# Last layer's expert retrieval split between the dense table stream (192 tokens) and a row gather (64 tokens)

A Trainium2 kernel in Tile, reviewed for correctness before it was run.

## The reference

~~~python
import math
import jax
import jax.numpy as jnp
from jax import lax
import numpy as np
D_MODEL = 1024
BATCH = 1
SEQ = 256
DEPTH = 2
GRID_W = 64
CTX_LEN = 256
DN_HEADS = 4
DN_HEAD_DIM = D_MODEL // 8
DN_WIDTH = DN_HEADS * DN_HEAD_DIM
POOL_WINDOWS = (2, 4, 8, 16)
POOL_GROUPS = len(POOL_WINDOWS)
POOL_WIDTH = D_MODEL // 4
POOL_GROUP_DIM = POOL_WIDTH // POOL_GROUPS
FNET_GROUPS = 4
FNET_WIDTH = D_MODEL - DN_WIDTH - POOL_WIDTH
FNET_GROUP_DIM = FNET_WIDTH // FNET_GROUPS
CONV_WIDTH = 4
CHUNK = 64
COL_QKV = 3 * DN_WIDTH
COL_BETA = COL_QKV + 2 * DN_HEADS
COL_ALPHA = COL_BETA + 2 * DN_HEADS
COL_Z = COL_ALPHA + DN_WIDTH
COL_POOL = COL_Z + POOL_WIDTH
COL_FNET = COL_POOL + FNET_WIDTH
IN_WIDTH = COL_FNET
PEER_HEADS = 8
N_KEYS = 128
N_EXPERTS = N_KEYS * N_KEYS
PEER_TOPK = 16
PEER_KEY_DIM = 256
PEER_KEY_HALF = PEER_KEY_DIM // 2
PEER_BLOCK = 128
N_MOD = 6
RMS_EPS = 1e-6
L2_EPS = 1e-6
kernel_name = 'hybrid_deltanet_pool_fnet_peer_dit'
def _rmsnorm(x, w):
    xf = x.astype(jnp.float32)
    y = xf * lax.rsqrt(jnp.mean(xf * xf, axis=-1, keepdims=True) + RMS_EPS)
    return (y * w.astype(jnp.float32)).astype(x.dtype)
def _l2norm(x):
    return x * lax.rsqrt(jnp.sum(x * x, axis=-1, keepdims=True) + L2_EPS)
def _modulate(h, shift, scale):
    return h * (1 + scale) + shift
def _short_conv(x, w):
    left = CONV_WIDTH // 2
    right = CONV_WIDTH - 1 - left
    return lax.conv_general_dilated(x, w[:, None, :].astype(x.dtype), window_strides=(1,),
                                    padding=[(left, right)],
                                    dimension_numbers=('NWC', 'WIO', 'NWC'),
                                    feature_group_count=x.shape[-1])
def _delta_prep(p_qkv, p_beta, p_alpha, conv_w, a_log, dt_bias):
    b, l, _ = p_qkv.shape
    qkv = jax.nn.silu(_short_conv(p_qkv, conv_w)).astype(jnp.float32)
    qkv = qkv.reshape(b, l, 3, DN_HEADS, DN_HEAD_DIM).transpose(2, 0, 3, 1, 4)
    q = _l2norm(qkv[0]) * (DN_HEAD_DIM ** -0.5)
    k = _l2norm(qkv[1])
    v = qkv[2]
    beta = jax.nn.sigmoid(p_beta.astype(jnp.float32)).reshape(b, l, 2, DN_HEADS).transpose(2, 0, 3, 1)
    a = p_alpha.astype(jnp.float32).reshape(b, l, 2, DN_HEADS).transpose(2, 0, 3, 1)
    g = -jnp.exp(a_log.astype(jnp.float32))[:, None, :, None] * jax.nn.softplus(
        a + dt_bias.astype(jnp.float32)[:, None, :, None])
    return q, k, v, g, beta
def _gated_delta_chunked(q, k, v, g, beta, s0):
    b, h, l, _ = q.shape
    dv = v.shape[-1]
    n = l // CHUNK
    q, k, v = (t.reshape(b, h, n, CHUNK, t.shape[-1]) for t in (q, k, v))
    g = jnp.cumsum(g.reshape(b, h, n, CHUNK), axis=-1)
    beta = beta.reshape(b, h, n, CHUNK)
    incl = jnp.tril(jnp.ones((CHUNK, CHUNK), dtype=bool))
    strict = jnp.tril(jnp.ones((CHUNK, CHUNK), dtype=bool), -1)
    decay = jnp.exp(jnp.where(incl, g[..., :, None] - g[..., None, :], -jnp.inf))
    k_beta = k * beta[..., None]
    lower = jnp.where(strict, jnp.einsum('bhnid,bhnjd->bhnij', k_beta, k) * decay, 0.0)
    a_mat = jnp.eye(CHUNK, dtype=jnp.float32) + lower
    rhs = jnp.concatenate([v * beta[..., None], k_beta * jnp.exp(g)[..., None]], axis=-1)
    sol = lax.linalg.triangular_solve(a_mat, rhs, left_side=True, lower=True, unit_diagonal=True)
    u, w = sol[..., :dv], sol[..., dv:]
    intra = jnp.where(incl, jnp.einsum('bhnid,bhnjd->bhnij', q, k) * decay, 0.0)
    q_decay = q * jnp.exp(g)[..., None]
    k_tail = k * jnp.exp(g[..., -1:] - g)[..., None]
    chunk_decay = jnp.exp(g[..., -1])
    xs = tuple(jnp.moveaxis(t, 2, 0) for t in (q_decay, k_tail, u, w, intra, chunk_decay))
    def step(s, inp):
        qd, kt, uc, wc, ac, dc = inp
        v_new = uc - jnp.einsum('bhcd,bhde->bhce', wc, s)
        o = jnp.einsum('bhcd,bhde->bhce', qd, s) + jnp.einsum('bhcj,bhje->bhce', ac, v_new)
        s = s * dc[..., None, None] + jnp.einsum('bhcd,bhce->bhde', kt, v_new)
        return s, o
    s_fin, o = lax.scan(step, s0, xs)
    return jnp.moveaxis(o, 0, 2).reshape(b, h, l, dv), s_fin
def _rev(t, on):
    return jnp.flip(t, axis=2) if on else t
def _bidir_delta(lat, ctx):
    ql, kl, vl, gl, bl = lat
    qc, kc, vc, gc, bc = ctx
    s0 = jnp.zeros((ql.shape[0], DN_HEADS, DN_HEAD_DIM, DN_HEAD_DIM), jnp.float32)
    o_lat = 0.0
    o_ctx = 0.0
    for d in range(2):
        rv = d == 1
        oc, sc = _gated_delta_chunked(_rev(qc, rv), _rev(kc, rv), _rev(vc, rv),
                                      _rev(gc[d], rv), _rev(bc[d], rv), s0)
        ol, _ = _gated_delta_chunked(_rev(ql, rv), _rev(kl, rv), _rev(vl, rv),
                                     _rev(gl[d], rv), _rev(bl[d], rv), sc)
        o_lat = o_lat + _rev(ol, rv)
        o_ctx = o_ctx + _rev(oc, rv)
    return o_lat, o_ctx
def _dn_output(o, zg, dn_norm_w):
    b, h, l, dh = o.shape
    o = o.transpose(0, 2, 1, 3)
    o = o * lax.rsqrt(jnp.mean(o * o, axis=-1, keepdims=True) + RMS_EPS) * dn_norm_w.astype(jnp.float32)
    o = o * jax.nn.silu(zg.astype(jnp.float32)).reshape(b, l, h, dh)
    return o.reshape(b, l, DN_WIDTH).astype(zg.dtype)
def _centred_window_mean(x, window):
    s_len = x.shape[2]
    cs = jnp.cumsum(x, axis=2)
    cs = jnp.concatenate([jnp.zeros_like(cs[:, :, :1]), cs], axis=2)
    pos = jnp.arange(s_len)
    lo = jnp.clip(pos - window // 2, 0, s_len)
    hi = jnp.clip(pos + window - window // 2, 0, s_len)
    total = jnp.take(cs, hi, axis=2) - jnp.take(cs, lo, axis=2)
    return total / (hi - lo).astype(x.dtype)[:, None]
def _pool_mix(p, w_pool, pool_scale, rows):
    b, l, _ = p.shape
    pg = p.astype(jnp.float32).reshape(b, rows, l // rows, POOL_GROUPS, POOL_GROUP_DIM)
    y = jnp.stack([_centred_window_mean(pg[..., i, :], w) - pg[..., i, :]
                   for i, w in enumerate(POOL_WINDOWS)], axis=-2)
    y = jnp.einsum('brsgc,gcd->brsgd', y, w_pool.astype(jnp.float32))
    return (y.reshape(b, l, POOL_WIDTH) * pool_scale.astype(jnp.float32)).astype(p.dtype)
def _fourier_mix(p, w_fnet):
    b, l, _ = p.shape
    pg = p.astype(jnp.float32).reshape(b, l, FNET_GROUPS, FNET_GROUP_DIM)
    y = jnp.fft.fft2(pg, axes=(1, 3), norm='ortho').real
    y = jnp.einsum('blgc,gcd->blgd', y, w_fnet.astype(jnp.float32))
    return y.reshape(b, l, FNET_WIDTH).astype(p.dtype)
def _mixer_out(p, o_dn, rows, dn_norm_w, w_pool, pool_scale, w_fnet, w_out):
    dn = _dn_output(o_dn, p[..., COL_ALPHA:COL_Z], dn_norm_w)
    pool = _pool_mix(p[..., COL_Z:COL_POOL], w_pool, pool_scale, rows)
    fnet = _fourier_mix(p[..., COL_POOL:COL_FNET], w_fnet)
    return jnp.concatenate([dn, pool, fnet], axis=-1) @ w_out
def _peer(h, w_query, sub_keys, expert_u, expert_v):
    t, d = h.shape
    q = (h @ w_query).astype(jnp.float32).reshape(t, PEER_HEADS, 2, PEER_KEY_HALF)
    scores = jnp.einsum('thpc,hpnc->thpn', q, sub_keys.astype(jnp.float32))
    s_top, i_top = lax.top_k(scores, PEER_TOPK)
    cand = s_top[:, :, 0, :, None] + s_top[:, :, 1, None, :]
    cand_idx = i_top[:, :, 0, :, None] * N_KEYS + i_top[:, :, 1, None, :]
    best, pos = lax.top_k(cand.reshape(t, PEER_HEADS, PEER_TOPK * PEER_TOPK), PEER_TOPK)
    idx = jnp.take_along_axis(cand_idx.reshape(t, PEER_HEADS, PEER_TOPK * PEER_TOPK), pos, axis=-1)
    gate = jax.nn.softmax(best, axis=-1)
    n_blk = t // PEER_BLOCK
    def retrieve(args):
        hb, ib, gb = args
        act = jax.nn.gelu(jnp.einsum('td,thkd->thk', hb, expert_u[ib]).astype(jnp.float32),
                          approximate=False)
        wgt = (gb * act).astype(hb.dtype)
        return jnp.einsum('thk,thkd->td', wgt, expert_v[ib])
    out = lax.map(retrieve, (h.reshape(n_blk, PEER_BLOCK, d),
                             idx.reshape(n_blk, PEER_BLOCK, PEER_HEADS, PEER_TOPK),
                             gate.reshape(n_blk, PEER_BLOCK, PEER_HEADS, PEER_TOPK)))
    return out.reshape(t, d)
def _layer(x, z, c, c_ctx, rows, update_ctx, w_mod, b_mod, norm1_w, norm2_w, w_in, conv_w,
           a_log, dt_bias, dn_norm_w, w_pool, pool_scale, w_fnet, w_out, w_query, sub_keys,
           expert_u, expert_v):
    b, l, d = x.shape
    m = z.shape[1]
    xs1, xc1, xg1, xs2, xc2, xg2 = jnp.split((jax.nn.silu(c) @ w_mod + b_mod)[:, None, :], N_MOD, axis=-1)
    zs1, zc1, zg1, zs2, zc2, zg2 = jnp.split(jax.nn.silu(c_ctx) @ w_mod + b_mod, N_MOD, axis=-1)
    px = _modulate(_rmsnorm(x, norm1_w), xs1, xc1) @ w_in
    pz = _modulate(_rmsnorm(z, norm1_w), zs1, zc1) @ (w_in if update_ctx else w_in[:, :COL_ALPHA])
    lat = _delta_prep(px[..., :COL_QKV], px[..., COL_QKV:COL_BETA], px[..., COL_BETA:COL_ALPHA],
                      conv_w, a_log, dt_bias)
    ctx_in = _delta_prep(pz[..., :COL_QKV], pz[..., COL_QKV:COL_BETA], pz[..., COL_BETA:COL_ALPHA],
                         conv_w, a_log, dt_bias)
    o_lat, o_ctx = _bidir_delta(lat, ctx_in)
    x = x + xg1 * _mixer_out(px, o_lat, rows, dn_norm_w, w_pool, pool_scale, w_fnet, w_out)
    if update_ctx:
        z = z + zg1 * _mixer_out(pz, o_ctx, 1, dn_norm_w, w_pool, pool_scale, w_fnet, w_out)
    hx = _modulate(_rmsnorm(x, norm2_w), xs2, xc2)
    x = x + xg2 * _peer(hx.reshape(b * l, d), w_query, sub_keys, expert_u, expert_v).reshape(b, l, d)
    if update_ctx:
        hz = _modulate(_rmsnorm(z, norm2_w), zs2, zc2)
        z = z + zg2 * _peer(hz.reshape(b * m, d), w_query, sub_keys, expert_u, expert_v).reshape(b, m, d)
    return x, z
def setup_inputs(seed: int = 0) -> dict:
    key = jax.random.key(seed)
    ks = jax.random.split(key, 24)
    d = D_MODEL
    def nrm(k, shape, scale):
        return jax.random.normal(k, shape, jnp.float32) * scale
    dt = jnp.exp(jax.random.uniform(ks[9], (DEPTH, 2, DN_HEADS), jnp.float32,
                                    minval=math.log(1e-3), maxval=math.log(1e-1)))
    return {
        'x': nrm(ks[0], (BATCH, SEQ, d), 1.0),
        'c': nrm(ks[1], (BATCH, d), 1.0),
        'ctx': nrm(ks[2], (BATCH, CTX_LEN, d), 1.0),
        'c_ctx': nrm(ks[3], (d,), 1.0),
        'w_mod': nrm(ks[4], (DEPTH, d, N_MOD * d), 0.5 * d ** -0.5),
        'b_mod': nrm(ks[5], (DEPTH, N_MOD * d), 0.02),
        'norm1_w': 1.0 + nrm(ks[6], (DEPTH, d), 0.02),
        'norm2_w': 1.0 + nrm(ks[7], (DEPTH, d), 0.02),
        'w_in': nrm(ks[8], (DEPTH, d, IN_WIDTH), d ** -0.5),
        'conv_w': nrm(ks[10], (DEPTH, CONV_WIDTH, COL_QKV), CONV_WIDTH ** -0.5),
        'a_log': jnp.log(jax.random.uniform(ks[11], (DEPTH, 2, DN_HEADS), jnp.float32, minval=1.0, maxval=16.0)),
        'dt_bias': dt + jnp.log(-jnp.expm1(-dt)),
        'dn_norm_w': 1.0 + nrm(ks[12], (DEPTH, DN_HEAD_DIM), 0.02),
        'w_pool': nrm(ks[13], (DEPTH, POOL_GROUPS, POOL_GROUP_DIM, POOL_GROUP_DIM), POOL_GROUP_DIM ** -0.5),
        'pool_scale': 1.0 + nrm(ks[14], (DEPTH, POOL_WIDTH), 0.1),
        'w_fnet': nrm(ks[15], (DEPTH, FNET_GROUPS, FNET_GROUP_DIM, FNET_GROUP_DIM), FNET_GROUP_DIM ** -0.5),
        'w_out': nrm(ks[16], (DEPTH, d, d), d ** -0.5),
        'w_query': nrm(ks[17], (DEPTH, d, PEER_HEADS * PEER_KEY_DIM), d ** -0.5),
        'sub_keys': nrm(ks[18], (DEPTH, PEER_HEADS, 2, N_KEYS, PEER_KEY_HALF), PEER_KEY_HALF ** -0.5),
        'expert_u': nrm(ks[19], (DEPTH, N_EXPERTS, d), d ** -0.5),
        'expert_v': nrm(ks[20], (DEPTH, N_EXPERTS, d), PEER_HEADS ** -0.5),
        'final_norm_w': 1.0 + nrm(ks[21], (d,), 0.02),
    }
def reference(x, c, ctx, c_ctx, w_mod, b_mod, norm1_w, norm2_w, w_in, conv_w, a_log, dt_bias,
              dn_norm_w, w_pool, pool_scale, w_fnet, w_out, w_query, sub_keys, expert_u, expert_v,
              final_norm_w):
    rows = x.shape[1] // GRID_W
    z = ctx
    for i in range(DEPTH):
        x, z = _layer(x, z, c, c_ctx, rows, i < DEPTH - 1, w_mod[i], b_mod[i], norm1_w[i], norm2_w[i],
                      w_in[i], conv_w[i], a_log[i], dt_bias[i], dn_norm_w[i], w_pool[i], pool_scale[i],
                      w_fnet[i], w_out[i], w_query[i], sub_keys[i], expert_u[i], expert_v[i])
    return _rmsnorm(x, final_norm_w)
_drawn_inputs = setup_inputs
def setup_inputs(seed=0):
    import zlib
    import numpy as np
    out = dict(_drawn_inputs(seed))
    spreads = {}
    factors = {'ctx': 3.07,
     'c_ctx': 4.297,
     'norm1_w': 5.262,
     'norm2_w': 34.901,
     'dn_norm_w': 8.0,
     'pool_scale': 2.756,
     'final_norm_w': 7.648}
    for name, (base, spread) in spreads.items():
        noise = np.random.default_rng([zlib.crc32(name.encode()), seed]).standard_normal(out[name].shape)
        drawn = base * np.exp(spread * noise) if base else spread * noise
        out[name] = jnp.asarray(drawn.astype(out[name].dtype))
    for name, factor in factors.items():
        out[name] = (out[name] * factor).astype(out[name].dtype)
    return out
~~~

## The kernel before

This version passed the check below.

Parts that the change does not touch are left out, as marked.

~~~python
from contextlib import ExitStack, contextmanager
import numpy as np
import concourse.bass as bass
import concourse.tile as tile
from concourse import mybir
F32 = mybir.dt.float32
F32R = mybir.dt.float32r
BF = mybir.dt.bfloat16
I32 = mybir.dt.int32
U32 = mybir.dt.uint32
AF = mybir.ActivationFunctionType
OP = mybir.AluOpType
AX = mybir.AxisListType
PS = bass.MemoryType.PSUM
D, T, KT, NB = 1024, 256, 8, 2
HEADS, TOPK, NKEYS = 8, 16, 128
NEXP = NKEYS * NKEYS
EPS = 1e-6
BIG = 1.0e30
WINDOWS = (2, 4, 8, 16)
CTX, LAT = 0, 1
LEVELS = (1, 2, 4, 8, 16, 32)
def _constants():
    c = {}
    c["ident"] = np.eye(128, dtype=np.float32)
    i = np.arange(128)
    same = (i[:, None] // 64) == (i[None, :] // 64)
# ... lines 28 to 36 left out
    lv = np.zeros((128, 2, 6, 128), np.float32)
    for n, s in enumerate(LEVELS):
        grp = (a // (2 * s)) == (b // (2 * s))
        lv[:, 0, n] = grp & ((a // s) % 2 == 1) & ((b // s) % 2 == 0)
# ... lines 41 to 54 left out
    def band(length):
        out = np.zeros((len(WINDOWS), T, T))
        for g, w in enumerate(WINDOWS):
            for r in range(T // length):
                for p in range(length):
                    lo, hi = max(p - w // 2, 0), min(p + w - w // 2, length)
                    out[g, r * length + lo : r * length + hi, r * length + p] += 1.0 / (hi - lo)
            out[g] -= np.eye(T)
        return out.reshape(len(WINDOWS), NB, 128, T).transpose(2, 1, 0, 3).astype(np.float32)
# ... lines 64 to 66 left out
    c["iota"] = np.tile(np.arange(128, dtype=np.float32)[None], (128, 1))
    return c
def _tiles(w, width):
    deep = 2048 // width
    n = w.shape[1]
    w = w.reshape(KT // deep, deep, 128, n // width, width).transpose(2, 3, 0, 1, 4)
    return np.ascontiguousarray(w.reshape(128, n // width, KT // deep, 2048))
def _columns(v):
    v = v.reshape(*v.shape[:-1], -1, 128)
    return np.ascontiguousarray(np.moveaxis(v, -1, 0))
def _layout(i):
    a = _constants()
    depth = i["w_in"].shape[0]
    a["x"] = i["x"][0]
    a["ctx"] = i["ctx"][0]
    cv = np.stack([_columns(i["c_ctx"]), _columns(i["c"][0])], 2)
    a["cvec"] = np.concatenate([cv, np.zeros((128, KT, 30), cv.dtype)], 2)
    a["bmod"] = _columns(i["b_mod"])
    a["norm"] = np.stack([_columns(i["norm1_w"]), _columns(i["norm2_w"])], 1)
    a["convw"] = np.ascontiguousarray(
        i["conv_w"].reshape(depth, 4, 12, 128).transpose(3, 0, 2, 1)
    )
    a["gates"] = np.stack([i["a_log"].reshape(depth, 8), i["dt_bias"].reshape(depth, 8)], 1)
    a["dnw"] = i["dn_norm_w"]
    a["psc"] = _columns(i["pool_scale"])
    def paired(w):
        out = np.zeros((128, depth, 2, 128), w.dtype)
        for p in range(2):
            out[:64, :, p, :64] = w[:, 2 * p].transpose(1, 0, 2)
            out[64:, :, p, 64:] = w[:, 2 * p + 1].transpose(1, 0, 2)
        return out
    a["wpool"] = paired(i["w_pool"])
    a["wfnet"] = paired(i["w_fnet"])
    a["fnw"] = i["final_norm_w"][None]
    for l in range(depth):
        a[f"wmod{l}"] = _tiles(i["w_mod"][l], 512)
        w = i["w_in"][l]
        a[f"win{l}"] = _tiles(w[:, :1536], 256)
        a[f"wba{l}"] = np.ascontiguousarray(w[:, 1536:1552].reshape(KT, 128, 16).transpose(1, 0, 2))
        a[f"wrest{l}"] = _tiles(w[:, 1552:], 512)
        a[f"wout{l}"] = _tiles(i["w_out"][l], 512)
        a[f"wq{l}"] = _tiles(i["w_query"][l], 256)
        k = i["sub_keys"][l].reshape(16, 128, 128)
        a[f"keys{l}"] = np.ascontiguousarray(k.transpose(2, 0, 1))
        if l < depth - 1:
            a[f"u{l}"], a[f"v{l}"] = i["expert_u"][l], i["expert_v"][l]
            a[f"uv{l}"] = np.concatenate([i["expert_u"][l], i["expert_v"][l]], 1)
        u = i["expert_u"][l].reshape(NKEYS, NKEYS, KT, 128).transpose(0, 3, 2, 1).reshape(NKEYS, 128, D)
        a[f"tab{l}"] = np.concatenate([u, i["expert_v"][l].reshape(NKEYS, 128, D)], 2)
    return {k: np.ascontiguousarray(v) for k, v in a.items()}
def _emit(tc, a, out, dbg=None, until=None):
    with ExitStack() as st:
        _body(st, tc, a, out, dbg, until)
def _body(st, tc, a, out, dbg, until):
    nc = tc.nc
    pe, dve, act, pool = nc.tensor, nc.vector, nc.scalar, nc.gpsimd
    depth = 2
    def mk(name, bufs, space=None):
        kw = {"space": space} if space is not None else {}
        return st.enter_context(tc.tile_pool(name=name, bufs=bufs, **kw))
    cp = mk("const", 1)
    wp = mk("weights", 2)
    rp = mk("rot", 2)
    dr = mk("dram", 1, bass.MemoryType.DRAM)
    pp = mk("ps", 1, PS)
    n_names = [0]
    def nm(s):
        n_names[0] += 1
        return f"{s}_{n_names[0]}"
    def const(name, src=None):
        src = a[name] if src is None else src
        t = cp.tile(list(src.shape), F32, tag=name, name=name)
        nc.sync.dma_start(t, src)
        return t
    BANKS = {"pj0": 1, "pj1": 1, "c0": 1, "c1": 1, "c2": 1, "po": 2, "s": 1}
    SB = 2
    KV = 114
    KVC = 2
    roles = {"ring": None, "split": None, "lo": "pool", "sb": 2, "wb": 1}
    @contextmanager
    def using(**kw):
        old = dict(roles)
        roles.update(kw)
        yield
        roles.clear()
        roles.update(old)
    turns = [0]
    class Stage:
        def __init__(self, name, side="left"):
            self.cm = tc.tile_pool(name=nm(name), bufs=1, side=side)
            self.pool = self.cm.__enter__()
        def __call__(self, tag, shape, bufs=1, dt=F32):
            return self.pool.tile(shape, dt, tag=tag, bufs=bufs, name=nm(tag))
        def close(self):
            self.cm.__exit__(None, None, None)
    def bank(shape, tag):
        tag = roles.get(tag, tag)
        tag = "s" if tag == "vb" else tag
        if tag == "pj":
            turns[0] += 1
            tag = f"pj{turns[0] % 2}"
        return pp.tile(shape, F32, tag=tag, bufs=BANKS[tag], name=nm(tag))
    def dump(key, t):
        if dbg is not None and key in dbg:
            nc.sync.dma_start(dbg[key], t)
    def to_rows(src, offset, n):
        return bass.AP(tensor=src.tensor, offset=src.offset + offset, ap=[[0, 128], [1, n]])
    cvec = const("cvec")
    ident = const("ident")
    bmod = const("bmod")
    norm = const("norm")
    X = {(LAT, b): cp.tile([128, D], F32, tag=f"x{b}", name=f"x{b}") for b in range(NB)}
# ... lines 179 to 181 left out
    def pool_tt(out, x, y, op):
        pool.tensor_tensor(out, x, y, op=op)
    def rsqrt(x, n, tag=""):
        y = rp.tile([128, 8], F32, tag="rs_y" + tag, name=nm("rsy"))[:, :n]
        t = rp.tile([128, 8], F32, tag="rs_t" + tag, name=nm("rst"))[:, :n]
        dve.tensor_scalar(t.bitcast(U32), x.bitcast(U32), 1, None, op0=OP.logical_shift_right)
        dve.tensor_scalar(y.bitcast(I32), t.bitcast(I32), -1.0, float(0x5F3759DF), op0=OP.mult, op1=OP.add)
        for _ in range(3):
            dve.tensor_tensor(t, y, y, OP.mult)
            dve.scalar_tensor_tensor(t, t, -0.5, x, op0=OP.mult, op1=OP.mult)
            dve.scalar_tensor_tensor(y, t, 1.5, y, op0=OP.add, op1=OP.mult)
        return y
    def two_parts(x, hi, lo):
        act.copy(hi, x)
        (pool_tt if roles["lo"] == "pool" else dve.tensor_tensor)(lo, x, hi.bitcast(F32), op=OP.subtract)
        return hi, lo
    def product(out, x, y, start, stop):
        pairs = [(x[0], y[0])] if len(x) == 1 else [(x[0], y[0]), (x[0], y[1]), (x[1], y[0])]
        for i, (u, v) in enumerate(pairs):
            pe.matmul(out, u, v, start=start and i == 0, stop=stop and i == len(pairs) - 1)
    def wtile(name, *index):
        ws = []
        ring, split = roles["ring"], roles["split"]
        for i in range(2):
            w = ring(f"w{i}", [128, 1024], roles["wb"]) if ring else wp.tile([128, 1024], F32, tag=f"w{i}", name=nm("w"))
            nc.sync.dma_start(w, a[name][(slice(None), *index)][:, i * 1024 : i * 1024 + 1024])
            ws.append(two_parts(w, *(split(f"{n}{i}", [128, 1024], roles["sb"], F32R) for n in "hl")) if split else (w,))
        def row(k, width):
            half, o = divmod(k * width, 1024)
            return [w[:, o : o + width] for w in ws[half]]
        return row
    mods = [cp.tile([128, 6, KT, 2], F32, tag=f"mod{l}", name=f"mod{l}") for l in range(depth)]
    def modulation(l, vecs):
        m = mods[l]
        for vec in vecs:
            for half in range(2):
                p = bank([128, 512], "pj")
                for kh in range(2):
                    w = wtile(f"wmod{l}", vec * 2 + half, kh)
                    for j in range(4):
                        pe.matmul(
                            p[32 * j : 32 * j + 32], cvec[:, kh * 4 + j, :], w(j, 512)[0],
                            start=(kh == 0), stop=(kh == 1), tile_position=(0, 32 * j),
                        )
                part = rp.tile([128, 512], F32, tag="row1", bufs=1, name=nm("part"))
                act.copy(part, p)
                p = bank([128, 4, 128], "c2")
                for i in range(4):
                    pe.transpose(p[:, i], part[:, i * 128 : i * 128 + 128], ident)
                mv = m[:, vec, half * 4 : half * 4 + 4, :]
                dve.tensor_reduce(
                    mv, p.rearrange("p i (j s) -> p i s j", j=4)[:, :, 0:2, :], AX.X, OP.add
                )
            mv = m[:, vec]
            dve.tensor_tensor(
                mv, mv, bmod[:, l, vec * KT : vec * KT + KT, None].to_broadcast([128, KT, 2]), OP.add
            )
    def scales(l, which, m, s):
        sc = rp.tile([128, KT], F32, tag="sc", bufs=4, name=nm("sc"))
        dve.scalar_tensor_tensor(sc, m[:, 3 * which + 1, :, s], 1.0, norm[:, which, l, :], op0=OP.add, op1=OP.mult)
        return sc, m[:, 3 * which, :, s]
    def in_rows(vec, half, tag):
        t = rp.tile([128, 512], F32, tag=tag, bufs=1 if tag == "row1" else 2, name=nm(tag))
        p = bank([128, 512], "c2")
        for k in range(4):
            pe.matmul(
                p[:, k * 128 : k * 128 + 128], vec[:, half * 4 + k : half * 4 + k + 1].to_broadcast([128, 128]),
                ident, start=True, stop=True,
            )
        act.copy(t, p)
        return t
    def normed(x, xn, tag, scratch=None):
        ss = rp.tile([128, 1], F32, tag="ss" + tag, name=nm("ss"))
        act.activation(xn if scratch is None else scratch, x, AF.Square, accum_out=ss)
        dve.tensor_scalar(ss, ss, 1.0 / D, EPS, op0=OP.mult, op1=OP.add)
        r = rsqrt(ss, 1, tag)
        dve.tensor_scalar(xn, x, r, None, op0=OP.mult)
        return xn
    def transposed(xns, sc, sh, hT):
        for k2 in range(KT // 2):
            p = bank([128, 2, T], f"c{k2 % 2}")
            for kk in range(2):
                k = 2 * k2 + kk
                for b in range(NB):
                    pe.transpose(p[:, kk, b * 128 : b * 128 + 128], xns[b][:, k * 128 : k * 128 + 128], ident)
            for kk in range(2):
                k = 2 * k2 + kk
                if kk:
                    act.activation(hT[:, k, :], p[:, kk, :], AF.Identity, scale=sc[:, k : k + 1], bias=sh[:, k : k + 1])
                else:
                    dve.tensor_scalar(
                        hT[:, k, :], p[:, kk, :], sc[:, k : k + 1], sh[:, k : k + 1], op0=OP.mult, op1=OP.add
                    )
        return hT
    def columns_by_feature(name, c, hs):
        w = wtile(name, c, 0)
        p = bank([128, 2, T], "pj")
        for half in range(2):
            o = slice(half * 128, half * 128 + 128)
            for k in range(KT):
                product(
                    p[:, half], [u[:, o] for u in w(k, 256)], [h[:, k, :] for h in hs], k == 0, k == KT - 1
                )
        return p
    def columns_by_token(name, n, h):
        ps = [bank([128, 512], "pj") for _ in range(NB)]
        for kh in range(2):
            w = wtile(name, n, kh)
            for kk in range(4):
                k = kh * 4 + kk
                for b in range(NB):
                    product(
                        ps[b], [x[:, b * 128 : b * 128 + 128] for x in h(k)], w(kk, 512), k == 0, k == KT - 1
                    )
        return ps
# ... lines 297 to 304 left out
    gates = cp.tile([128, depth * 16], F32, tag="gates", name="gates")
# ... lines 306 to 315 left out
    places = cp.tile([128, TOPK, TOPK], BF, tag="places", name="places")
    dve.tensor_copy(places, iota[:, 0:TOPK, None].to_broadcast([128, TOPK, TOPK]))
    S_fin = {}
    CB = 1
# ... lines 320 to 515 left out
    def scan(l, s, full, state, tl, chains=4):
# ... lines 517 to 523 left out
        def prepare(i):
# ... lines 525 to 534 left out
            L = tl(f"L{u2}", [128, 4, 128])
# ... lines 536 to 538 left out
            AT = qd = None
            if full:
                AT = tl(f"AT{u2}", [128, 4, 128])
# ... lines 542 to 549 left out
            def level(n):
                C = tl(f"C{u2}", [128, 4, 128], CB)
# ... lines 552 to 556 left out
            C = level(0)
            X_ = tl(f"Xi{u2}", [128, 4, 128])
            XT = tl(f"XT{u2}", [128, 4, 128])
# ... lines 560 to 562 left out
            for n in range(1, 6):
                C = level(n)
                p = heads(tag, lambda o, h: pe.matmul(o, C[:, h], XT[:, h], start=True, stop=True))
                Q = tl(f"Q{u2}", [128, 4, 128])
# ... lines 567 to 569 left out
                if n < 5:
                    p = heads(tag, lambda o, h: pe.transpose(o, XT[:, h], ident))
                    X_ = tl(f"Xi{u2}", [128, 4, 128])
# ... lines 573 to 585 left out
        S = {}
        order = ((0, 0), (1, 1), (1, 0), (0, 1))
        for step in range(4):
# ... lines 589 to 591 left out
            for d in range(2):
# ... lines 593 to 606 left out
                if not (s == LAT and step == 3):
# ... lines 608 to 610 left out
                    Sn = (rp.tile([128, 4, 128], F32, tag=f"S{d}", bufs=1, name=nm("S")) if step % 2 else tl(f"S{d}", [128, 4, 128]))
# ... lines 612 to 629 left out
        return po
    def update(l, s, m, state, po, tl):
        zs, mix = state["zs"], state["mix"]
        parts = (("dmixh", F32R), ("dmixl", F32R)) if roles["split"] else (("dmix", F32),)
# ... lines 634 to 660 left out
    def select(l, sp, hs, pair, gates, groups, after=lambda h: None):
# ... lines 662 to 674 left out
        def together(*chains):
            chains = list(chains)
            while chains:
                for c in list(chains):
                    if next(c, c) is c:
                        chains.remove(c)
                    else:
                        yield
        def scores(h):
            p = columns_by_feature(f"wq{l}", h, hs)
            keys = sp("keys", [128, 2, 128], 2)
# ... lines 686 to 705 left out
        def by_pair(h, tv, ti):
# ... lines 707 to 729 left out
            start = sp("start", [128, NB, TOPK])
            dve.tensor_scalar(start, row, 4.0, 48.0, op0=OP.mult, op1=OP.add)
            yield
            dve.scalar_tensor_tensor(start, row, 16.0, start, op0=OP.mult, op1=OP.min)
# ... lines 734 to 747 left out
            for n in (8, 4, 2):
                dve.tensor_tensor(oh[:, :, 0:n], oh[:, :, 0:n], oh[:, :, n : 2 * n], OP.add)
                yield
            dve.tensor_tensor(
                pair(h), *(oh[:, :, i].rearrange("p (b i) k -> p b i k", b=NB) for i in range(2)), OP.add
            )
            after(h)
            yield
            if h + 1 == sum(groups[: n_groups[0] + 1]):
                n = groups[n_groups[0]]
                n_groups[0] += 1
# ... lines 759 to 763 left out
                sm = sp(f"sm{n}", [128, NB, n])
                dve.tensor_reduce(sm, gt, AX.X, OP.add)
                yield
                dve.reciprocal(sm, sm)
# ... lines 768 to 772 left out
        for h in range(HEADS):
            tv, ti, chain = by_key(scores(h))
            for _ in together(chain, last):
                pass
# ... lines 777 to 779 left out
    def residual(l, s, m, accs):
        g2 = [in_rows(m[:, 5, :, s], n, "row2") for n in range(2)]
        for n in range(2):
            cs = slice(n * 512, n * 512 + 512)
            for b in range(NB):
                t = rp.tile([128, 512], F32, tag="upd2", bufs=1, name=nm("upd"))
                dve.tensor_tensor(t, accs[b][n], g2[n], OP.mult)
                dve.tensor_tensor(X[s, b][:, cs], X[s, b][:, cs], t, OP.add)
        for b in range(NB):
            dump(f"xp{l}{s}{b}", X[s, b])
    def gather_select(l, s, m, rows, done):
        idx = rows("idx", [128, NB, HEADS * TOPK], 1, I32)
        idx_t = rows("idx_t", [128, T], 1, I32)
        gate = rows("gate", [128, NB, HEADS, TOPK])
        st = {}
        sc, sh = scales(l, 1, m, s)
        h2 = [normed(X[s, b], rows(f"h2{b}", [128, D]), f"n{b}") for b in range(NB)]
        done()
        sp = Stage("select")
        with using(c0="po", c1="po"):
            hT = transposed(h2, sc, sh, sp("hT", [128, KT, T]))
        def by_token():
            for b in range(NB):
                for half in range(2):
                    p = bank([128, 4, 128], f"c{half}")
                    for k in range(4):
                        pe.transpose(p[:, k], hT[:, half * 4 + k, b * 128 : b * 128 + 128], ident)
                    act.copy(h2[b][:, half * 512 : half * 512 + 512], p.rearrange("p a b -> p (a b)"))
        def pair(h):
            keys[0] = sp("pair", [128, NB, 2, TOPK], 2)
            return keys[0]
        def after(h):
            if h == 0:
                by_token()
            for t in (idx, idx_f):
                dve.scalar_tensor_tensor(
                    t[:, :, h * TOPK : h * TOPK + TOPK], keys[0][:, :, 0], float(NKEYS), keys[0][:, :, 1],
                    op0=OP.mult, op1=OP.add,
                )
        keys = [None]
        idx_f = sp("idx_f", [128, NB, HEADS * TOPK])
        select(l, sp, (hT,), pair, lambda h, n: gate[:, :, h : h + n], GROUPS, after)
        p = bank([128, T], "c2")
        for b in range(NB):
            pe.transpose(p[:, b * 128 : b * 128 + 128], idx_f[:, b], ident)
        dve.tensor_copy(idx_t, p)
        for b in range(NB):
            st["h2", b], st["idx", b], st["gate", b] = h2[b], idx[:, b], gate[:, b]
            dump(f"idx{l}{s}{b}", st["idx", b])
            dump(f"gate{l}{s}{b}", st["gate", b])
        st["idx_t"] = idx_t
        sp.close()
        return st
    GROUPS = (1, 2, 5)
    def gather_rows(l, s, m, rows, st):
        pairs, half = 32, 64
        n_choices = HEADS * TOPK
        def fetch(make, table, width, bufs, index):
            t = make("uv", [128, width], bufs)
            pool.indirect_dma_start(
                out=t, out_offset=None, in_=a[f"{table}{l}"], in_offset=bass.IndirectOffsetOnAxis(ap=index, axis=0)
            )
            return t
        def by_choice(make, b):
            wz = make("wz", [128, half, pairs])
            pool.memset(wz, 0.0)
            spots_of = wz.rearrange("p (g r) c -> p g (r c)", g=2)[:, :, 0 : pairs * pairs : pairs + 1]
            dots = make("dots", [128, n_choices])
            for j in range(n_choices):
                u = fetch(make, "u", D, ROWS, st["idx", b][:, j : j + 1])
                dve.scalar_tensor_tensor(
                    u, u, 1.0, st["h2", b], op0=OP.mult, op1=OP.mult, accum_out=dots[:, j : j + 1]
                )
                yield
            act.activation(dots, dots, AF.Gelu)
            dve.tensor_tensor(dots, dots, st["gate", b].rearrange("p h k -> p (h k)"), OP.mult)
            p = bank([128, 128], "vb")
            pe.transpose(p, dots, ident)
            w_t = make("w_t", [128, 128])
            act.copy(w_t, p)
            for t0 in range(0, 128, half):
                dve.tensor_copy(spots_of, w_t[:, t0 : t0 + half].rearrange("p (g r) -> p g r", g=2))
                p = bank([128, 512], "vb")
                for r in range(pairs):
                    vs = []
                    for g in range(2):
                        t = b * 128 + t0 + g * pairs + r
                        vs.append(fetch(make, "v", D, ROWS, st["idx_t"][:, t : t + 1]))
                        yield
                    for n in range(2):
                        for g in range(2):
                            o = 32 * (2 * n + g)
                            pe.matmul(
                                p[o : o + 32], wz[:, g * pairs + r], vs[g][:, n * 512 : n * 512 + 512],
                                start=(r == 0), stop=(r == pairs - 1), tile_position=(0, o),
                            )
                o = make("sum", [128, 512])
                act.copy(o, p)
                for n in range(2):
                    act.dma_start(
                        st["h2", b][t0 : t0 + half, n * 512 : n * 512 + 512], o[n * half : n * half + half]
                    )
        def by_token(make, b):
            acc = rows("acc", [128, D])
            for j in range(n_choices):
                uv = fetch(make, "uv", 2 * D, (ROWS + 1) // 2, st["idx", b][:, j : j + 1])
                dot = make("dot", [128, 1], 4)
                dve.scalar_tensor_tensor(
                    uv[:, 0:D], uv[:, 0:D], 1.0, st["h2", b], op0=OP.mult, op1=OP.mult, accum_out=dot
                )
                act.activation(dot, dot, AF.Gelu)
                act.activation(dot, dot, AF.Copy, scale=st["gate", b][:, j // TOPK, j % TOPK : j % TOPK + 1])
                if j == 0:
                    dve.tensor_scalar(acc, uv[:, D:], dot, None, op0=OP.mult)
                else:
                    dve.scalar_tensor_tensor(acc, uv[:, D:], dot, acc, op0=OP.mult, op1=OP.add)
                yield
            return acc
        make = Stage("by_choice")
        yield from by_choice(make, 0)
        make.close()
        make = Stage("by_token")
        acc = yield from by_token(make, 1)
        make.close()
        halves = [[t[:, n * 512 : n * 512 + 512] for n in range(2)] for t in (st["h2", 0], acc)]
        residual(l, s, m, halves)
    TG, IG = 16, 8
    LAG = (17, 32)
    ROWS, EARLY = 7, 256
    AHEAD = 100000
    HB = {"u": 2, "v": 2}
    def dense_select(l, s, m, dp, side):
        Hh = dp("Hh", [128, KT, T], 1, F32R)
        Hl = dp("Hl", [128, KT, T], 1, F32R)
        sp = Stage("select", side)
        chosen = dp("chosen", [128, 3, T])
        sc, sh = scales(l, 1, m, s)
        xns = [normed(X[s, b], sp("xn", [128, D], 2), f"n{b}") for b in range(NB)]
        hT = transposed(xns, sc, sh, sp("hT", [128, KT, T]))
        act.copy(Hh, hT)
        pool_tt(Hl, hT, Hh.bitcast(F32), op=OP.subtract)
        sel = sp("sel", [128, NB, 3, HEADS, TOPK])
        select(
            l, sp, (Hh, Hl) if roles["split"] else (hT,), lambda h: sel[:, :, 0:2, h],
            lambda h, n: sel[:, :, 2, h : h + n], (HEADS,),
        )
        for b in range(NB):
            p = bank([128, 3, 128], f"c{b}")
            for i in range(3):
                pe.transpose(p[:, i], sel[:, b, i].rearrange("p h k -> p (h k)"), ident)
            act.copy(chosen[:, :, b * 128 : b * 128 + 128], p)
        sp.close()
        return Hh, Hl, chosen
    def build(chosen, gdram, side, banks):
        bp = Stage("build", side)
        for tg in range(T // TG):
            gs = bp("gs", [128, NKEYS, TG], 2)
            for t4 in range(0, TG, 4):
                t0 = tg * TG + t4
                p = bank([128, 4, 128], banks[t0 // 4 % len(banks)])
                two = bp("two", [128, 4, 128], 3)
                dve.tensor_tensor(
                    two, chosen[:, 1, t0 : t0 + 4, None].to_broadcast([128, 4, 128]),
                    iota[:, None, :].to_broadcast([128, 4, 128]), OP.is_equal,
                )
                one = bp("one", [128, 4, 128], 3)
                for t in range(4):
                    key, gate = (chosen[:, i, t0 + t : t0 + t + 1] for i in (0, 2))
                    dve.tensor_scalar(one[:, t], iota, key, gate, op0=OP.is_equal, op1=OP.mult)
                    pe.matmul(p[:, t], two[:, t], one[:, t], start=True, stop=True)
                act.copy(gs[:, :, t4 : t4 + 4].rearrange("p i t -> p t i"), p)
            nc.sync.dma_start(gdram[:, tg], gs)
        bp.close()
    def stream(l, gdram, Hh, Hl, make_u, make_v, lag, between=()):
        acc = [[bank([128, 512], tag) for _ in range(2)] for tag in ("po", "pj")]
        scores = bank([128, 2, T], "s")
        def table(i, half, name, eng, make):
            raw = wp.tile([128, D], F32, tag=f"w{half}", name=nm("w"))
            nc.sync.dma_start(raw, a[f"tab{l}"][i][:, half * D : half * D + D])
            if half:
                hi = cp.tile([128, D], F32R, tag=f"x{i % 2}", name=nm("hv"))
            else:
                hi = make("h" + name, [128, D], HB[name], F32R)
            lo = make("l" + name, [128, D], 2, F32R)
            act.copy(hi, raw)
            eng(lo, raw, hi.bitcast(F32), op=OP.subtract)
            return hi, lo
        acts = {}
        def first(i):
            hi, lo = table(i, 0, "u", dve.tensor_tensor, make_u)
            p = scores[:, i % 2]
            for k in range(KT):
                ks = slice(k * 128, k * 128 + 128)
                pe.matmul(p, hi[:, ks], Hh[:, k], start=(k == 0), stop=False)
                pe.matmul(p, hi[:, ks], Hl[:, k], start=False, stop=False)
                pe.matmul(p, lo[:, ks], Hh[:, k], start=False, stop=(k == KT - 1))
            w = acts[i] = make_u("we", [128, T], lag + 1)
            act.activation(w, p, AF.Gelu)
        def second(i):
            if i % IG == 0:
                acts["g"] = make_v("g", [128, T // TG, IG, TG], 2)
                nc.sync.dma_start(acts["g"], gdram[:, :, i : i + IG, :])
            g = acts["g"][:, :, i % IG]
            hi, lo = table(i, 1, "v", dve.tensor_tensor, make_v)
            w = acts.pop(i)
            wt = w.rearrange("p (a t) -> p a t", t=TG)
            wh = make_v("wh", [128, T], 2, F32R)
            dve.tensor_tensor(wt, wt, g, OP.mult)
            act.copy(wh, w)
            wl = make_v("wl", [128, T], 2, F32R)
            dve.tensor_tensor(wl, w, wh.bitcast(F32), op=OP.subtract)
            for b in range(NB):
                ts = slice(b * 128, b * 128 + 128)
                for j, (x, y) in enumerate(((wh, hi), (wh, lo), (wl, hi))):
                    for n in range(2):
                        pe.matmul(
                            acc[b][n], x[:, ts], y[:, n * 512 : n * 512 + 512],
                            start=(i == 0 and j == 0), stop=(i == NKEYS - 1 and j == 2),
                        )
        between = dict(between)
        for i in range(NKEYS + lag):
            if i in between:
                between[i]()
            if i < NKEYS:
                first(i)
            if i >= lag:
                second(i - lag)
        return acc
    def gdram():
        return dr.tile([128, T // TG, NKEYS, TG], F32, tag="g", name=nm("gd"))
    m = mods[0]
    sw, ck, cc = Stage("split", "right"), Stage("keep", "right"), Stage("columns", "right")
    with using(split=sw, lo="dve"):
        c_state = columns(0, CTX, m, True, ck, cc)
    cc.close()
    for b, src in enumerate(by_block("x")):
        nc.sync.dma_start(X[LAT, b], src)
    cs = Stage("scan", "right")
    c_po = scan(0, CTX, True, c_state, cs)
    cs.close()
    with using(c2="s", pj="s"):
        modulation(0, (2, 4, 3, 5))
    cu = Stage("update", "right")
    with using(split=sw, lo="dve"):
        update(0, CTX, m, c_state, c_po, cu)
    cu.close()
    rows = Stage("rows")
    cw = Stage("select_weights")
    with using(c0="s", c1="s", pj="po", ring=cw):
        chosen = gather_select(0, CTX, m, rows, lambda: (ck.close(), sw.close()))
    cw.close()
    fetching = gather_rows(0, CTX, m, rows, chosen)
    for _ in range(EARLY):
        next(fetching)
    with tc.high_priority(AHEAD):
        lk, lc = Stage("keep", "right"), Stage("columns", "right")
        l_state = columns(0, LAT, m, True, lk, lc)
        lc.close()
        ls = Stage("scan", "right")
        l_po = scan(0, LAT, True, l_state, ls)
        ls.close()
        lu = Stage("update", "right")
        update(0, LAT, m, l_state, l_po, lu)
        lu.close()
        lk.close()
    dp = Stage("dense", "right")
    su = Stage("stream_u", "right")
    with tc.high_priority(AHEAD):
        Hh, Hl, keys = dense_select(0, LAT, m, dp, "right")
        gd = gdram()
        build(keys, gd, "right", ("c0", "c1"))
    sv = Stage("stream_v", "right")
    xdram = dr.tile([NB, 128, D], F32, tag="x", name="xd")
    for b in range(NB):
        nc.sync.dma_start(xdram[b], X[LAT, b])
    with using(pj="po"):
        modulation(1, (1, 0))
    def context():
        for _ in fetching:
            pass
        rows.close()
        ck, cc = Stage("keep"), Stage("columns")
        with using(pj="c2", ring=cc):
            c_state = columns(1, CTX, mods[1], False, ck, cc)
        cc.close()
        for b in range(NB):
            X[LAT, b] = kx(f"x{b}", [128, D])
            nc.sync.dma_start(X[LAT, b], xdram[b])
        cs = Stage("scan")
        scan(1, CTX, False, c_state, cs, KVC)
        cs.close()
        ck.close()
    sums = stream(0, gd, Hh, Hl, su, sv, LAG[0], {KV: context})
    with using(c2="s"):
        residual(0, LAT, m, sums)
    sv.close()
    su.close()
    dp.close()
    m = mods[1]
    sw, lk, lc = Stage("split", "right"), Stage("keep", "right"), Stage("columns", "right")
    with using(split=sw, lo="dve", c0="po", c1="po", c2="s", sb=1):
        l_state = columns(1, LAT, m, True, lk, lc)
    lc.close()
    ls = Stage("scan", "right")
    l_po = scan(1, LAT, True, l_state, ls)
    ls.close()
    with using(c2="s", pj="s"):
        modulation(1, (2, 4, 3, 5))
    lu = Stage("update", "right")
    with using(split=sw, lo="dve", sb=1):
        update(1, LAT, m, l_state, l_po, lu)
    lu.close()
    lk.close()
    sw.close()
    dp = Stage("dense", "right")
    su = Stage("stream_u", "right")
    sw = Stage("split")
    with using(split=sw):
        Hh, Hl, keys = dense_select(1, LAT, m, dp, "right")
    sw.close()
    sv = Stage("stream_v")
    gd = gdram()
    build(keys, gd, "right", ("c0", "c1", "c2"))
    residual(1, LAT, m, stream(1, gd, Hh, Hl, su, sv, LAG[1]))
    sv.close()
    su.close()
    dp.close()
    final = Stage("final")
    fnw = final("fnw", [128, D])
    nc.sync.dma_start(fnw, to_rows(a["fnw"], 0, D))
    for b in range(NB):
        xn = normed(X[LAT, b], final(f"xn{b}", [128, D]), f"n{b}")
        dve.tensor_tensor(xn, xn, fnw, OP.mult)
        nc.sync.dma_start(out[b * 128 : (b + 1) * 128, :], xn)
    for t in (final, kx):
        t.close()
def kernel(**inputs):
    import concourse.bacc as bacc
    from concourse.bass_utils import run_bass_kernel_spmd
    arrays = _layout({k: np.asarray(v) for k, v in inputs.items()})
    nc = bacc.Bacc("TRN2", target_bir_lowering=False, num_devices=1)
    aps = {
        k: nc.dram_tensor(f"in_{k}", v.shape, mybir.dt.from_np(v.dtype), kind="ExternalInput").ap()
        for k, v in arrays.items()
    }
    out = nc.dram_tensor("out", (T, D), F32, kind="ExternalOutput").ap()
    with tile.TileContext(nc, schedule_with_timeline_sim=True) as tc:
        _emit(tc, aps, out)
    r = run_bass_kernel_spmd(nc, [{f"in_{k}": v for k, v in arrays.items()}], core_ids=[0])
    return r.results[0]["out"].reshape(1, T, D)
~~~

## The change

In the last layer the latent tokens no longer all pass through the dense expert stream. The last `FEW = 64` tokens have their chosen rows of `expert_u` and `expert_v` fetched by indirect DMA, which gives the otherwise idle gather path work beside the stream. The stream, the gate tables and their DRAM tile shrink to `n_tok = 192` columns. Its second product is turned round, so that features lie on partitions and 192 tokens on the free axis. The sums are then transposed back, joined with the gathered rows in `y`, and handed to `residual`.

~~~diff
--- before.py
+++ after.py
@@ -107,10 +107,10 @@
         a[f"wout{l}"] = _tiles(i["w_out"][l], 512)
         a[f"wq{l}"] = _tiles(i["w_query"][l], 256)
         k = i["sub_keys"][l].reshape(16, 128, 128)
         a[f"keys{l}"] = np.ascontiguousarray(k.transpose(2, 0, 1))
+        a[f"u{l}"], a[f"v{l}"] = i["expert_u"][l], i["expert_v"][l]
         if l < depth - 1:
-            a[f"u{l}"], a[f"v{l}"] = i["expert_u"][l], i["expert_v"][l]
             a[f"uv{l}"] = np.concatenate([i["expert_u"][l], i["expert_v"][l]], 1)
         u = i["expert_u"][l].reshape(NKEYS, NKEYS, KT, 128).transpose(0, 3, 2, 1).reshape(NKEYS, 128, D)
         a[f"tab{l}"] = np.concatenate([u, i["expert_v"][l].reshape(NKEYS, 128, D)], 2)
     return {k: np.ascontiguousarray(v) for k, v in a.items()}
@@ -907,9 +907,9 @@
     LAG = (17, 32)
     ROWS, EARLY = 7, 256
     AHEAD = 100000
     HB = {"u": 2, "v": 2}
-    def dense_select(l, s, m, dp, side):
+    def dense_select(l, s, m, dp, side, rows=None):
         Hh = dp("Hh", [128, KT, T], 1, F32R)
         Hl = dp("Hl", [128, KT, T], 1, F32R)
         sp = Stage("select", side)
         chosen = dp("chosen", [128, 3, T])
@@ -927,13 +927,76 @@
             p = bank([128, 3, 128], f"c{b}")
             for i in range(3):
                 pe.transpose(p[:, i], sel[:, b, i].rearrange("p h k -> p (h k)"), ident)
             act.copy(chosen[:, :, b * 128 : b * 128 + 128], p)
+        if rows is not None:
+            ts = slice(T - FEW, T)
+            idx_f = sp("idx_f", [128, FEW])
+            dve.scalar_tensor_tensor(idx_f, chosen[:, 0, ts], float(NKEYS), chosen[:, 1, ts], op0=OP.mult, op1=OP.add)
+            idx_t = rows("idx_t", [128, FEW], 1, I32)
+            dve.tensor_copy(idx_t, idx_f)
+            idx = rows("idx", [128, FEW], 1, I32)
+            p = bank([128, FEW], "c0")
+            for c in range(2):
+                cs = slice(c * FEW, c * FEW + FEW)
+                pe.matmul(p[cs], idx_f, ident[:, cs], start=True, stop=True)
+            dve.tensor_copy(idx, p)
+            h2 = rows("h2", [128, D])
+            for half in range(2):
+                p = bank([128, 4, 128], f"c{half}")
+                for k in range(4):
+                    for c in range(2):
+                        pe.matmul(
+                            p[c * FEW : c * FEW + FEW, k], hT[:, half * 4 + k, ts], ident, start=True, stop=True
+                        )
+                act.copy(h2[:, half * 512 : half * 512 + 512], p.rearrange("p a b -> p (a b)"))
+            few.update(h2=h2, idx=idx, idx_t=idx_t, gate=chosen[:, 2, ts])
         sp.close()
         return Hh, Hl, chosen
-    def build(chosen, gdram, side, banks):
+    FEW = 64
+    few = {}
+    def gather_few(l, rows):
+        pairs = 32
+        y = rows("y", [128, D])
+        wz = rows("wz", [128, FEW, pairs])
+        pool.memset(wz, 0.0)
+        spots_of = wz.rearrange("p (g r) c -> p g (r c)", g=2)[:, :, 0 : pairs * pairs : pairs + 1]
+        def fetch(table, index):
+            t = rows("uv", [128, D], ROWS)
+            pool.indirect_dma_start(
+                out=t, out_offset=None, in_=a[f"{table}{l}"], in_offset=bass.IndirectOffsetOnAxis(ap=index, axis=0)
+            )
+            return t
+        dots = rows("dots", [128, FEW])
+        for j in range(FEW):
+            u = fetch("u", few["idx"][:, j : j + 1])
+            dve.scalar_tensor_tensor(u, u, 1.0, few["h2"], op0=OP.mult, op1=OP.mult, accum_out=dots[:, j : j + 1])
+        p = bank([128, FEW], "vb")
+        for c in range(2):
+            cs = slice(c * FEW, c * FEW + FEW)
+            pe.matmul(p[cs], dots, ident[:, cs], start=True, stop=True)
+        w_t = rows("w_t", [128, FEW])
+        act.activation(w_t, p, AF.Gelu)
+        dve.tensor_tensor(w_t, w_t, few["gate"], OP.mult)
+        dve.tensor_copy(spots_of, w_t.rearrange("p (g r) -> p g r", g=2))
+        p = bank([128, 512], "vb")
+        for r in range(pairs):
+            vs = [fetch("v", few["idx_t"][:, g * pairs + r : g * pairs + r + 1]) for g in range(2)]
+            for n in range(2):
+                for g in range(2):
+                    o = 32 * (2 * n + g)
+                    pe.matmul(
+                        p[o : o + 32], wz[:, g * pairs + r], vs[g][:, n * 512 : n * 512 + 512],
+                        start=(r == 0), stop=(r == pairs - 1), tile_position=(0, o),
+                    )
+        o = rows("sum", [128, 512])
+        act.copy(o, p)
+        act.copy(y[FEW:, 512:], o[FEW:])
+        act.dma_start(y[FEW:, 0:512], o[0:FEW])
+        return y
+    def build(chosen, gdram, side, banks, n=T):
         bp = Stage("build", side)
-        for tg in range(T // TG):
+        for tg in range(n // TG):
             gs = bp("gs", [128, NKEYS, TG], 2)
             for t4 in range(0, TG, 4):
                 t0 = tg * TG + t4
                 p = bank([128, 4, 128], banks[t0 // 4 % len(banks)])
@@ -949,11 +1012,11 @@
                     pe.matmul(p[:, t], two[:, t], one[:, t], start=True, stop=True)
                 act.copy(gs[:, :, t4 : t4 + 4].rearrange("p i t -> p t i"), p)
             nc.sync.dma_start(gdram[:, tg], gs)
         bp.close()
-    def stream(l, gdram, Hh, Hl, make_u, make_v, lag, between=()):
+    def stream(l, gdram, Hh, Hl, make_u, make_v, lag, between=(), n_tok=T):
         acc = [[bank([128, 512], tag) for _ in range(2)] for tag in ("po", "pj")]
-        scores = bank([128, 2, T], "s")
+        scores = bank([128, 2, n_tok], "s")
         def table(i, half, name, eng, make):
             raw = wp.tile([128, D], F32, tag=f"w{half}", name=nm("w"))
             nc.sync.dma_start(raw, a[f"tab{l}"][i][:, half * D : half * D + D])
             if half:
@@ -969,29 +1032,39 @@
             hi, lo = table(i, 0, "u", dve.tensor_tensor, make_u)
             p = scores[:, i % 2]
             for k in range(KT):
                 ks = slice(k * 128, k * 128 + 128)
-                pe.matmul(p, hi[:, ks], Hh[:, k], start=(k == 0), stop=False)
-                pe.matmul(p, hi[:, ks], Hl[:, k], start=False, stop=False)
-                pe.matmul(p, lo[:, ks], Hh[:, k], start=False, stop=(k == KT - 1))
-            w = acts[i] = make_u("we", [128, T], lag + 1)
+                pe.matmul(p, hi[:, ks], Hh[:, k, 0:n_tok], start=(k == 0), stop=False)
+                pe.matmul(p, hi[:, ks], Hl[:, k, 0:n_tok], start=False, stop=False)
+                pe.matmul(p, lo[:, ks], Hh[:, k, 0:n_tok], start=False, stop=(k == KT - 1))
+            w = acts[i] = make_u("we", [128, n_tok], lag + 1)
             act.activation(w, p, AF.Gelu)
         def second(i):
             if i % IG == 0:
-                acts["g"] = make_v("g", [128, T // TG, IG, TG], 2)
+                acts["g"] = make_v("g", [128, n_tok // TG, IG, TG], 2)
                 nc.sync.dma_start(acts["g"], gdram[:, :, i : i + IG, :])
             g = acts["g"][:, :, i % IG]
             hi, lo = table(i, 1, "v", dve.tensor_tensor, make_v)
             w = acts.pop(i)
             wt = w.rearrange("p (a t) -> p a t", t=TG)
-            wh = make_v("wh", [128, T], 2, F32R)
+            wh = make_v("wh", [128, n_tok], 2, F32R)
             dve.tensor_tensor(wt, wt, g, OP.mult)
             act.copy(wh, w)
-            wl = make_v("wl", [128, T], 2, F32R)
+            wl = make_v("wl", [128, n_tok], 2, F32R)
             dve.tensor_tensor(wl, w, wh.bitcast(F32), op=OP.subtract)
+            terms = ((wh, hi), (wh, lo), (wl, hi))
+            if n_tok < T:
+                for k in range(KT):
+                    for j, (x, y) in enumerate(terms):
+                        pe.matmul(
+                            acc[k // 4][k // 2 % 2][:, k % 2 * n_tok : k % 2 * n_tok + n_tok],
+                            y[:, k * 128 : k * 128 + 128], x,
+                            start=(i == 0 and j == 0 and k % 2 == 0), stop=(i == NKEYS - 1 and j == 2 and k % 2 == 1),
+                        )
+                return
             for b in range(NB):
                 ts = slice(b * 128, b * 128 + 128)
-                for j, (x, y) in enumerate(((wh, hi), (wh, lo), (wl, hi))):
+                for j, (x, y) in enumerate(terms):
                     for n in range(2):
                         pe.matmul(
                             acc[b][n], x[:, ts], y[:, n * 512 : n * 512 + 512],
                             start=(i == 0 and j == 0), stop=(i == NKEYS - 1 and j == 2),
@@ -1004,10 +1077,10 @@
                 first(i)
             if i >= lag:
                 second(i - lag)
         return acc
-    def gdram():
-        return dr.tile([128, T // TG, NKEYS, TG], F32, tag="g", name=nm("gd"))
+    def gdram(n=T):
+        return dr.tile([128, n // TG, NKEYS, TG], F32, tag="g", name=nm("gd"))
     m = mods[0]
     sw, ck, cc = Stage("split", "right"), Stage("keep", "right"), Stage("columns", "right")
     with using(split=sw, lo="dve"):
         c_state = columns(0, CTX, m, True, ck, cc)
@@ -1094,15 +1167,36 @@
     dp = Stage("dense", "right")
     su = Stage("stream_u", "right")
     sw = Stage("split")
     with using(split=sw):
-        Hh, Hl, keys = dense_select(1, LAT, m, dp, "right")
+        Hh, Hl, keys = dense_select(1, LAT, m, dp, "right", dp)
     sw.close()
+    rows = Stage("rows")
+    n_tok = T - FEW
+    gd = gdram(n_tok)
+    build(keys, gd, "right", ("c0", "c1"), n_tok)
+    with using(vb="c2"):
+        y = gather_few(1, rows)
     sv = Stage("stream_v")
-    gd = gdram()
-    build(keys, gd, "right", ("c0", "c1", "c2"))
-    residual(1, LAT, m, stream(1, gd, Hh, Hl, su, sv, LAG[1]))
+    sums = stream(1, gd, Hh, Hl, su, sv, LAG[1], n_tok=n_tok)
+    yT = sv("yT", [128, KT, n_tok])
+    for i in range(4):
+        (act.copy if i % 2 else dve.tensor_copy)(
+            yT[:, 2 * i : 2 * i + 2], sums[i // 2][i % 2][:, 0 : 2 * n_tok].rearrange("p (k t) -> p k t", k=2)
+        )
+    halves = []
+    for b, n in enumerate((128, n_tok - 128)):
+        ps = [bank([128, 512], t) for t in (("c0", "c1"), ("c2", "s"))[b]]
+        for k in range(KT):
+            pe.transpose(ps[k // 4][0:n, k % 4 * 128 : k % 4 * 128 + 128], yT[:, k, b * 128 : b * 128 + n], ident)
+        if b:
+            for i in range(2):
+                act.copy(y[0:n, i * 512 : i * 512 + 512], ps[i][0:n])
+            ps = [y[:, i * 512 : i * 512 + 512] for i in range(2)]
+        halves.append(ps)
+    residual(1, LAT, m, halves)
     sv.close()
+    rows.close()
     su.close()
     dp.close()
     final = Stage("final")
     fnw = final("fnw", [128, D])
~~~

## The check

The check is the build for the chip, then a run in the instruction-level simulator with its race detector on. The run must end, and the outputs must be finite and agree with the reference within bounds. The ways it can end:

A. it passes
B. a data race: two accesses to the same memory (SBUF, PSUM or DRAM) that nothing orders, a PSUM bank conflict among them
C. a semaphore race: a wait that different increments can meet, or an increment or clear that is not ordered with a wait and can change what the wait sees
D. deadlock or hang: instructions wait on each other for ever, whether the build finds the cycle, the simulator stops, or the run times out
E. NaN or inf turns up in an output or on the way
F. wrong values: finite, but they differ from the reference by more than the check allows
G. a read of memory that was never written or still holds another tile's data, or an access out of bounds
H. the build refuses the kernel: no space, an operand or instruction that the hardware rules do not allow, or a check of the builder such as low-precision accumulation
I. the chip stops the program with an error

## The review, before the run

**PSUM accumulation in the turned product.** This is the riskiest change.
- Each of four banks holds two feature blocks at columns 0:192 and 192:384, which is 1536 of 2048 bytes.
- Only the even block starts: `start=(i == 0 and j == 0 and k % 2 == 0)`. The PSUM page of the Trainium skill says such a start clears the written bits of the whole bank in the quadrants written. The odd block's first matmul, with `start=False`, therefore overwrites.
- The even block's later terms add to bits already set, and no second start follows.
- Tile orders accesses to one bank of a tile, so the odd block cannot pass the start. Both also need the same `wh` and `hi`.
- The evacuation reads only `0 : 2 * n_tok`, so columns 384:512 are never read.
- Block `k` lies in `acc[k // 4][k // 2 % 2]`, and `yT[:, 2 * i : 2 * i + 2]` takes it from `sums[i // 2][i % 2]`. The indices agree.

**Outputs at partition 64 without `tile_position`.** `pe.matmul(p[cs], idx_f, ident[:, cs], ...)` writes partitions 64:128 with M=64. The older column-tiled calls visible here pass the position explicitly, including 96. Column 64 with a 64-wide output is a legal tile and follows from the output's start. This place deserves the least trust, because no visible older line uses the default there.

**Gather layouts.**
- `p[c*64+t, j] = idx_f[c*64+j, t]`, so `idx` holds token `t` in both halves, with choices 0–63 above and 64–127 below.
- `h2` is duplicated over both halves in the same way. `dots[c*64+t, j]` is therefore the right dot product.
- The second matmul pair returns it to `[choice, token]`, which matches `few["gate"] = chosen[:, 2, ts]` with `ts` = 192:256.
- The index is `chosen0 * 128 + chosen1`, matching the row order of `expert_u`. It stays below 16384, so fp32 products with the identity are exact.
- `spots_of` steps 33 through 1024 and gives 32 diagonal places. Output partition `32*(2n+g)+r` is token `32g+r`, column half `n`.
- The copy fills `y[64:, 512:]` and the DMA fills `y[64:, 0:512]`. Transposed tokens 128–191 fill `y[0:64]`. All of `y` is written before `residual`, and Tile tracks the DMA.

**Banks.**
- `build` uses c0 and c1, the gather uses c2 through `using(vb="c2")`, and the stream uses po×2, pj0, pj1 and s. That is eight.
- At the end c0 and c1 hold tokens 0–127, and c2 and s hold the 64 others. Those are copied to `y` before `in_rows` asks for c2, so no slot cycle arises.
- Transposes with n=64 take `[128, 64]` to `[64, 128]`. Only `[0:n]` is read.

**SBUF space.**
- During the stream: dp 23.5 KiB, su about 41 (33 × 768 B plus 16 KiB), sv about 29, rows about 42.5. The total is about 136 KiB.
- Layer 0 already holds dp 19, su 34, sv 28 and its row pools 54 together, about 135 KiB, on the same base.
- During selection dp+su is smaller than before: `we` loses about 8 KiB and `h2`, `idx` and `idx_t` add 4.5.

**Pools and buffers.**
- `sw` closes before `rows` opens. `sv` closes before `rows` on the left, and `su` before `dp` on the right.
- `uv` has 7 buffers and at most two per trip are needed together. `we` has lag+1 = 33.

**Dense side.**
- 192/16 = 12 groups. `build` writes `gdram[:, 0..11]` and `g` is `[128, 12, 8, 16]`, so the shapes match.
- The smaller DRAM tile shares tag `g`.
- Score halves at 0 and 768 bytes stay in one bank.

**Inputs.** `u1` and `v1` now exist for the last layer. Semaphores are all Tile's. The gathered dot products and sums stay in fp32, so accuracy does not fall.

Chances: A 0.80, B 0.02, C 0.01, D 0.03, E 0.01, F 0.04, G 0.02, H 0.06, I 0.01.

Forecast: A.

## The result

The version passed the check. It also gave the right result on a Trainium2 chip.

## Which parts matter

Each of these was run through the same check:

- the change without its part at lines 973 to 980 (from `pe.matmul(p, hi[:, ks], Hh[:, k], start=(k == 0), stop=False)`) of the kernel before: was refused by the build ("AssertionError: matmul output free dimension mismatch: expected 256 (rhs free dimension), but got 192 /   line 119, in _emit: _body(st, tc, a, out, dbg, until) /   line 1180, in _body: sums = stream(1, gd, Hh, Hl, su, sv, LAG[1], n_tok=n_tok)")
- the change without its part at lines 986 to 993 (from `wh = make_v("wh", [128, T], 2, F32R)`) of the kernel before: was refused by the build ("AssertionError: tensor_copy free size mismatch: AP[0] has 256 elements per partition, AP[1] has 192 elements per partition /   line 119, in _emit: _body(st, tc, a, out, dbg, until) /   line 1170, in _body: sums = stream(1, gd, Hh, Hl, su, sv, LAG[1], n_tok=n_tok)")

## Why

The check passed, and a run on a Trainium2 chip gave the right result. None of the counterfactual slips below was run, except the two parts left out at the end.

**Two groups in one bank.** The turned product puts an even and an odd feature block into each of four banks, at columns 0:192 and 192:384.
- Only the even block starts: `start=(i == 0 and j == 0 and k % 2 == 0)`. In code order `k` is outer and `j` inner, so at `i == 0` the three terms of `k = 0` come first.
- The PSUM page of the Trainium skill says a start clears the written bits of the whole bank in the quadrants written. The first term of `k = 1`, without a start, then finds clear bits and overwrites. Every later term adds. Tile keeps accesses to one bank of a tile in order.
- Without `and k % 2 == 0`, the start of `k = 1` would clear the bits of `k = 0`. The first term at `i == 1` would then overwrite the sums of `i == 0` in every even block. On a chip the result would be finite and wrong (not run).
- The even columns never receive a stop flag. The same page says that flag has no observable effect on hardware, and the simulator accepted it.

**Unwritten columns.** The evacuation reads `0 : 2 * n_tok`, which is 384 of 512 columns. Reading the whole bank would touch columns this tile never wrote (not run).

**Layout of the gathered tokens.** `idx` and `h2` hold 64 tokens twice; `idx` has choices 0–63 on the lower half and 64–127 on the upper.
- The pair of matmuls on `dots` brings the products back to `[choice, token]`, the layout of `chosen[:, 2, ts]`.
- `dense_select` places `idx`, `idx_t` and `h2` in `dp`, which outlives `sp.close()`. Had they been made with `sp`, they would have been read after their pool closed (not run).
- The outputs at partition 64 carry no `tile_position`. The build took them and the values came out right.

**Joining the halves.** `y[0:64]` receives tokens 128–191 from the transposes. `y[64:]` receives tokens 192–255 from `act.copy(y[FEW:, 512:], o[FEW:])` and `act.dma_start(y[FEW:, 0:512], o[0:FEW])`. The left half goes by DMA, from partitions 0–63 to 64–127. `residual` reads `y` only after all of these, which Tile tracks.

**Banks.** The gather's `vb="c2"` is outside the stream's po, pj0, pj1 and s. The banks c2 and s of the last transposes are copied to `y` before `in_rows` asks for c2. Had `ps` stayed on those banks, `in_rows` would have come before the residual's reads of c2 while waiting for the slot they hold (not run).

**Parts left out.** Both runs were refused at a shape check.
- Without the first product's part, a matmul had 256 columns of `Hh` against an output of 192.
- Without the second product's part, the message names a copy of 256 against 192. `act.copy(wh, w)` fits, with `wh` still `[128, T]`.

They show that the operands in these two mismatches must follow `n_tok`; each build stopped at its first mismatch. They stop before any value is computed, so they do not test the start flags.

**Not settled.** Nothing isolates the start flag, the default tile position, or the exactness of the index through the identity matmul. Only the whole was shown right. No time is given, so whether the gather hides beside the stream is open.

## On a chip

In general a simulator pass leaves open how silicon treats the written bits of a bank shared by two groups; by the Trainium skill's PSUM page a mistake there gives wrong numbers and no error. Here a chip run is reported with the right result, which closes that for this kernel as run. Its speed is not shown.

## The review in hindsight

The forecast was right. The deciding step was working out the shared bank: "Only the even block starts", so "the odd block's first matmul, with `start=False`, therefore overwrites". That rests on one line of code, one rule of PSUM and Tile's order within a bank, and the passing values agree with it. The token and choice layouts were also traced to the end, including which rows of `y` come from where.

There are real gaps. The stop flag, which the even block never gets, was not discussed. The SBUF count took the peak to be the stream and leaned on "on the same base", which the lines shown do not let anyone count. The build stage was not counted: `gs` 16 KiB, `two` 6 and `one` 6 make 28 KiB beside `rows`, `dp` and `su`, about 135 KiB, so it comes out about as large. The exactness of the index through a matmul was asserted, not shown. The place given least trust, the outputs at partition 64 without `tile_position`, proved sound.

## What to carry to other kernels

When two accumulation groups open at once share a PSUM bank and quadrants, give a start only to the first matmul issued there and, as here, a stop only to the last, check that the first writes every quadrant the groups use and is ordered before the others, keep the columns disjoint, and evacuate only columns that were written. When a token count shrinks inside a shared helper, follow it through every operand: the two runs with parts left out were both refused on a 256 against 192 mismatch. Those refusals check widths only, so the start flags and layouts still have to be traced by hand.
